# A change to a kernel

A Trainium2 kernel in raw Bass. Each change is traced through the code before it is run; then its result is given, and at the end why.

## The inputs

From the reference program:

~~~python
D_MODEL = 1024
BATCH = 1
SEQ = 1024
DEPTH = 2
DEC_BATCH = 1
DEC_SEQ = 64
PAST_LEN = 256
CHUNK = 64
MIX_W = D_MODEL
W_A = MIX_W // 2
W_B = MIX_W - W_A
HD_A = 64
N_HEADS_A = W_A // HD_A
N_KV_A = 2
N_IDX = 4
IDX_DIM = 64
MAX_TOPK = 256
HD_B = 128
N_HEADS_B = W_B // HD_B
Q_BLOCK = 128
ROPE_THETA = 10000.0
EPS = 1e-6
IDX_SCALE = (IDX_DIM ** -0.5) * (N_IDX ** -0.5)
IN_SIZES = (W_A, N_KV_A * HD_A, N_KV_A * HD_A, W_A,
            N_IDX * IDX_DIM, IDX_DIM, N_IDX,
            W_B, W_B, W_B, W_B)
IN_W = sum(IN_SIZES)
kernel_name = 'hymba_dsa_retention_stream_step'
_drawn_inputs = setup_inputs
def setup_inputs(seed: int = 0) -> dict:
    key = jax.random.key(seed)
    ks = jax.random.split(key, 16)
    f32 = jnp.float32
    D = D_MODEL
    return {
        'x_prompt': jax.random.normal(ks[0], (BATCH, SEQ, D), f32),
        'x_sample': jax.random.normal(ks[1], (DEC_BATCH, DEC_SEQ, D), f32),
        'cache_k_a': jax.random.normal(ks[2], (DEPTH, DEC_BATCH, PAST_LEN, N_KV_A, HD_A), f32),
        'cache_v_a': jax.random.normal(ks[3], (DEPTH, DEC_BATCH, PAST_LEN, N_KV_A, HD_A), f32),
        'cache_kidx_a': jax.random.normal(ks[4], (DEPTH, DEC_BATCH, PAST_LEN, IDX_DIM), f32),
        'state_s_b': 0.5 * jax.random.normal(ks[5], (DEPTH, DEC_BATCH, N_HEADS_B, HD_B, HD_B), f32),
        'c_prompt': jax.random.normal(ks[6], (BATCH, D), f32),
        'c_sample': jax.random.normal(ks[7], (DEC_BATCH, D), f32),
        'w_ada': 0.5 * (D ** -0.5) * jax.random.normal(ks[8], (DEPTH, D, 3 * D), f32),
        'b_ada': 0.02 * jax.random.normal(ks[9], (DEPTH, 3 * D), f32),
        'g_pre': 1.0 + 0.05 * jax.random.normal(ks[10], (DEPTH, D), f32),
        'w_in': (D ** -0.5) * jax.random.normal(ks[11], (DEPTH, D, IN_W), f32),
        'w_out': (MIX_W ** -0.5) * jax.random.normal(ks[12], (DEPTH, MIX_W, D), f32),
        'g_post': 1.0 + 0.05 * jax.random.normal(ks[13], (DEPTH, D), f32),
    }
def setup_inputs(seed=0):
    import zlib
    import numpy as np
    out = dict(_drawn_inputs(seed))
    spreads = {}
    factors = {}
    for name, (base, spread) in spreads.items():
        noise = np.random.default_rng([zlib.crc32(name.encode()), seed]).standard_normal(out[name].shape)
        drawn = base * np.exp(spread * noise) if base else spread * noise
        out[name] = __import__('jax').numpy.asarray(drawn.astype(out[name].dtype))
    for name, factor in factors.items():
        out[name] = (out[name] * factor).astype(out[name].dtype)
    return out
~~~

## The kernel

This version passes the check below. Parts that the changes do not touch are left out, as marked.

~~~python
from contextlib import ExitStack
import numpy as np
import concourse.bass as bass
from concourse import mybir
ALU = mybir.AluOpType
ACT = mybir.ActivationFunctionType
F32 = mybir.dt.float32
F32R = mybir.dt.float32r
BF16 = mybir.dt.bfloat16
I32 = mybir.dt.int32
P = 128
D = 1024
KT = D // P
DEPTH = 2
SEQ = 1024
DEC = 64
PAST = 256
PT_ = SEQ // P
NT = PT_ + 1
SAMPLE = PT_
# ... lines 21 to 38 left out
NCH = len(KIND)
STEPS = DEPTH * NCH * NT
RET0, GATE, ATT0, OUT0, OUT1 = 1, 5, 6, 8, 9
# ... lines 42 to 53 left out
def step_of(l, c, t):
    return (l * NCH + c) * NT + t
def lct(g):
    return g // (NCH * NT), g // NT % NCH, g % NT
# ... lines 58 to 86 left out
SCORE_COLS = score_offset(NT)
# ... lines 88 to 103 left out
    for g, last in ((i + 1, False), (i + 2, True)):
# ... lines 105 to 178 left out
    before = sum(n for k, n in ADA_QUOTA.items() if k < g)
# ... lines 180 to 199 left out
    turns, logits = ["vec"], []
# ... lines 201 to 235 left out
RAWS = 3
# ... lines 237 to 280 left out
    def wait_taken(self, eng, key):
        slot, turn = self.place(key)
        eng.wait_ge(self.taken[slot], turn + 1)
# ... lines 284 to 287 left out
class Stores:
    def __init__(self, sem):
        self.sem, self.issued = sem, 0
    def add(self, dma):
        dma.then_inc(self.sem, 16)
        self.issued += 16
# ... lines 294 to 296 left out
def build(nc, x_prompt, x_sample, cache_k_a, cache_v_a, cache_kidx_a, state_s_b, c_prompt, c_sample,
# ... lines 298 to 301 left out
    with ExitStack() as ctx:
        def sb(name, shape, dt=F32):
            return ctx.enter_context(nc.sbuf_tensor(name, shape, dt))
        def sem(name):
            return ctx.enter_context(nc.semaphore(name))
        ret_dram = nc.dram_tensor("ret_dram", (NT, P, 512), F32, kind="Internal").ap()
        att_dram = nc.dram_tensor("att_dram", (NT, P, 512), F32, kind="Internal").ap()
# ... lines 309 to 320 left out
        U = sb("U", [P, 6016])
# ... lines 322 to 330 left out
        pre_scale = sb("pre_scale", [P, DEPTH, KT, 2])
        pre_shift = sb("pre_shift", [P, DEPTH, KT, 2])
        post_gate = sb("post_gate", [P, DEPTH, KT, 2])
# ... lines 334 to 388 left out
        gate_rows = [U[:, 4096:5120], probsT_more[:, 1024:2048]]
        y1 = [U[:, 5120:5632], probs_last[:, 0:512]]
        y0 = score[:, 0:SCORE_COLS].rearrange("p (t n) -> p t n", t=NT)
# ... lines 392 to 405 left out
        proj = [bank("proj0"), bank("proj1")]
# ... lines 407 to 409 left out
        ada_banks = proj + logit_banks
# ... lines 411 to 440 left out
        proj_taken = sem("proj_taken")
# ... lines 442 to 456 left out
        pv_done = sem("pv_done")
        out_full = sem("out_full")
        out_taken = sem("out_taken")
        ret_out = sem("ret_out")
        gate_scaled = sem("gate_scaled")
# ... lines 462 to 467 stand in the diff
        input_rooted = sem("input_rooted")
        diagonal_ready = sem("diagonal_ready")
        masks_done = sem("masks_done")
        last_squared = sem("last_squared")
        dve_done = sem("dve_done")
# ... lines 473 to 482 left out
        turns = Ring(turn_banks, TURN_AT, turn_full, turn_taken)
# ... lines 484 to 496 left out
        def x_slot(n):
            return n % 3
        def x_before(n):
            return [m for m in range(n) if x_slot(m) == x_slot(n)]
        def xt(n):
            return third_input if n < NT and x_slot(n) == 2 else xt_slots[x_slot(n)]
# ... lines 503 to 508 left out
        def wait_x(eng, n):
            eng.wait_ge(x_landed[x_slot(n)], 16 * (len(x_before(n)) + 1))
# ... lines 511 to 543 left out
        def _(sp):
            def load_x(src_p, src_s, n, t):
                if t == SAMPLE:
                    sp.dma_start(xt(n)[0:DEC, :], src_s).then_inc(x_landed[x_slot(n)], 16)
                else:
                    sp.dma_start(xt(n), src_p).then_inc(x_landed[x_slot(n)], 16)
# ... lines 550 to 553 left out
            def load_raw(n):
# ... lines 555 to 557 left out
                dst = w_raw[:, n % RAWS, :]
                l, c, k = s // KT // NCH, s // KT % NCH, s % KT
                src = w_in[l, k * P:(k + 1) * P, :]
                if KIND[c] == "idx":
                    dma = sp.dma_start(dst[:, 0:324], src[:, Q_I:Q_B])
                elif KIND[c] == "ret":
                    part = src[:, Q_B:G_END].rearrange("p (s h n) -> p s h n", s=4, h=NHB)
                    dma = sp.dma_start(dst.rearrange("p (s n) -> p s n", s=4), part[:, :, c - RET0, :])
                elif KIND[c] == "gate":
                    dma = sp.dma_start(dst, src[:, G_A:Q_I])
                elif KIND[c] == "att":
                    n_ = c - ATT0
                    sp.dma_start(dst[:, 0:256], src[:, 256 * n_:256 * (n_ + 1)]).then_inc(raw_landed[n % RAWS], 16)
                    kv = src[:, K_A:G_A].rearrange("p (s h n) -> p s h n", s=2, h=NKV)
                    dma = sp.dma_start(dst[:, 256:384].rearrange("p (s n) -> p s n", s=2), kv[:, :, n_, :])
                else:
                    a = (c - OUT0) * 512
                    dma = sp.dma_start(dst, w_out[l, k * P:(k + 1) * P, a:a + 512])
# ... lines 576 to 598 left out
            for dst, src in ((cos_b, t_cos_b), (sin_b, t_sin_b), (causal, t_causal)):
                sp.dma_start(dst[:], src).then_inc(tables_landed, 16)
# ... lines 601 to 610 left out
            x_stores = [Stores(s) for s in x_stored]
            for i in range(-1, STEPS + 2):
                while raw < len(RAW) and i + 2 < STEPS and RAW[raw] in \
                        [("w", weight_slice(g)) for g in (i + 1, i + 2) if g < STEPS]:
# ... lines 615 to 622 left out
                if kind(i) in ("idx", "att"):
# ... lines 624 to 627 left out
                    if kind(i) == "idx":
                        dst = ki_prompt[l, 0, t * P:(t + 1) * P, :] if t < SAMPLE else ki_sample[l, 0]
                    else:
                        h = c - ATT0
                        dst = k_prompt[l, 0, t * P:(t + 1) * P, h, :] if t < SAMPLE else k_sample[l, 0, :, h, :]
                        blk = t if t < SAMPLE else SAMPLE_BLOCK
                        vdst = v_prompt[l, 0, t * P:(t + 1) * P, h, :] if t < SAMPLE else v_sample[l, 0, :, h, :]
                        value_stores.add(sp.dma_start(vdst, values[0:n, h, blk, :]))
                    key_stores[ROPE[i] % 2].add(sp.dma_start(dst, src[0:n, :]))
                if kind(i + 1) in ("idx", "att") and lct(i + 1)[2] == 2:
# ... lines 638 to 645 left out
                    if kind(i + 1) == "att":
                        sp.wait_ge(proj_taken, i + 2)
# ... lines 648 to 650 left out
                if kind(i + 1) == "ret" and lct(i + 1)[2] == 4:
                    l, c, _ = lct(i + 1)
                    if c > RET0:
                        sp.wait_ge(out_full, RET[i + 1] // NT * NT)
                        logits.wait_taken(sp, ("kv", step_of(l, c - 1, SAMPLE)))
# ... lines 656 to 659 left out
                if kind(j) == "ret" and lct(j)[2] in (SAMPLE - 1, SAMPLE):
                    l, c, t = lct(j)
                    logits.wait_taken(sp, ("kv", j))
                    dst = s_prompt if t < SAMPLE else s_sample
                    state_stores.add(sp.dma_start(dst[l, 0, c - RET0], state_out[:, int(t == SAMPLE), :]))
                j = i - 3
                if roots_ret(i - 1) is not None:
# ... lines 667 to 670 left out
                    ret_stores.add(sp.dma_start(ret_dram[t - 2:t + 1, :, a:a + P].rearrange("t p n -> p t n"),
                                                o_raw[:, o:o + 3, :]))
                if kind(i) == "gate":
                    l, c, t = lct(i)
                    sp.wait_ge(proj_taken, i + 1)
                    gate_stores[t % 2].add(sp.dma_start(gates_dram[t], gate_a[:, t % 2, :]))
                if kind(i - 3) == "att":
# ... lines 678 to 681 left out
                    if t < SAMPLE:
                        att_stores[n % 2].add(sp.dma_start(att_dram[t, :, a:a + 256], att_out[:, n % 2, :]))
                    else:
                        dst = att_dram[t, :, a:a + 256].rearrange("p (s n) -> p s n", n=P)[:, :, 0:DEC]
                        src = att_out[:, n % 2, 0:P].rearrange("p (s n) -> p s n", n=DEC)
                        att_stores[n % 2].add(sp.dma_start(dst, src))
# ... lines 688 to 706 left out
                if 0 <= g < STEPS and lct(g)[1] == OUT0:
# ... lines 708 to 711 left out
                        sp.wait_ge(mix_low_ready, l * NT + t)
                    sp.dma_start(by_slice(mixed[0], t), by_slice(att_dram[t], t)).then_inc(mixed_landed[0], 16)
                    if t:
                        turns.wait_full(sp, ("mix", l, t - 1, 1))
                    sp.dma_start(mixed[1], ret_dram[t]).then_inc(mixed_landed[1], 16)
# ... lines 717 to 728 stand in the diff
                    x_stores[x_slot(n)].wait(sp)
                    m = x_before(n)[-1]
                    m = min(m, DEPTH * NT - 1)
                    if turned_raw(m // NT, m % NT):
                        turns.wait_full(sp, ("h", m // NT, m % NT, 1))
# ... lines 734 to 742 left out
            for st in (value_stores, ret_stores, state_stores, *att_stores, *gate_stores, *key_stores, *x_stores):
                st.wait(sp)
        @block.tensor
        def _(pe):
# ... lines 747 to 750 left out
            def ada_columns(out, row):
                for q in range(4):
                    ins = nc.tensor.matmul(out[:, 2 * q:2 * q + 2], row[:, q * P:(q + 1) * P], cols[:, 4, 0:2],
# ... lines 754 to 760 left out
            def project(g, quarter):
# ... lines 762 to 770 left out
                if quarter == 0:
                    if g >= 2:
                        pe.wait_ge(proj_taken, g - 1)
                per = KT // QUARTERS
                for k in range(quarter * per, (quarter + 1) * per):
# ... lines 776 to 778 left out
                    out = proj[g % 2][:, 0:w]
# ... lines 780 to 887 left out
            pe.wait_ge(rows_landed, 16 * (4 + 3 * DEPTH))
            nv_rows = 2 * KT + DEPTH * 40
# ... lines 890 to 893 left out
            def turn_input(l, t):
                pe.wait_ge(diagonal_ready, diagonal_ordinal(l, t) + 1)
                n = tokens(t)
                for u in (0, 1):
                    key = ("h", l, t, u)
                    turns.wait_free(pe, key)
                    for b in range(4):
                        k = 4 * u + b
                        ins = nc.tensor.matmul(turns.bank(key)[:, b * P:(b + 1) * P],
                                               xt(l * NT + t)[0:n, k * P:(k + 1) * P], diagonal(l, t)[0:n, :],
# ... lines 904 to 926 left out
            for i in range(-1, STEPS + 2):
                for q in range(QUARTERS):
                    if i + 1 < STEPS:
# ... lines 930 to 938 left out
                    if q == group_quarter(i) and 0 <= i < STEPS and ada_group(i) is not None:
# ... lines 940 to 963 left out
                if gate_spread(i):
                    l, s = gate_spread(i)
                    pe.wait_ge(mods_ready, 1)
                    for u in (0, 1):
                        key = ("gg", l, s, u)
                        turn(key, [post_gate[:, l, 4 * u + b, s:s + 1].to_broadcast([P, P]) for b in range(4)])
        @block.scalar
        def _(act):
            for dst, src in ((ident, t_ident), (cols, t_cols)):
                act.dma_start(dst[:], src).then_inc(rows_landed, 16)
# ... lines 974 to 977 left out
            for l in range(DEPTH):
# ... lines 979 to 983 left out
            nv_rows = 2 * KT + DEPTH * 40
# ... lines 985 to 988 left out
            turns.take(nc.scalar.activation(vec[:, 0:nv_rows], turns.bank("vec")[:, 0:nv_rows], ACT.Copy), "vec")
            squared = []
            def square(src, total, signal, value, dump):
                if squared:
                    act.wait_ge(*squared[-1])
                nc.scalar.activation(dump, src, ACT.Square, scale=D ** -0.5, accum_out=total).then_inc(signal, 1)
                squared.append((signal, value))
            def split_weights(s):
# ... lines 997 to 1002 left out
                nc.scalar.activation(w_hi[:, s % WS, 0:w], w_raw[:, n % RAWS, 0:w], ACT.Copy).then_inc(w_hi_ready, 1)
            def split_hidden(l, t):
                if l:
                    act.wait_ge(proj_done, step_of(l - 1, OUT1, t) + 1)
                for u in (0, 1):
                    turns.wait_taken(act, ("h", l, t, u))
                    nc.scalar.activation(high_half(t, u), by_slice(xn(l, t)[:, u * 512:(u + 1) * 512], t),
                                         ACT.Copy).then_inc(h_hi_ready, 1)
            def take_projection(g):
                l, c, t = lct(g)
                act.wait_ge(proj_done, g + 1)
                src = proj[g % 2]
                if kind(g - 1) == "idx" and kind(g) == "ret":
                    act.wait_ge(proj_taken, g)
                if t == SAMPLE:
# ... lines 1018 to 1021 left out
                    nc.scalar.activation(sample_low[:, 0:w], src[DEC:P, 0:w], ACT.Copy).then_inc(low_copied, 1)
                    act.wait_ge(sample_summed, g // NT + 1)
                if kind(g) in ("idx", "ret", "att"):
# ... lines 1025 to 1029 left out
                    dst = rows[:, ro % 4, :]
                if kind(g) == "idx":
# ... lines 1032 to 1035 left out
                    if t == SAMPLE:
                        nc.scalar.activation(w_idx[0:DEC, t % 4, :], src[0:DEC, 320:324], ACT.Copy, scale=IDX_SCALE)
                        nc.scalar.activation(w_idx[DEC:P, t % 4, :], src[0:DEC, 320:324], ACT.Copy,
                                             scale=IDX_SCALE).then_inc(index_weights_ready, 1)
                    else:
                        nc.scalar.activation(w_idx[:, t % 4, :], src[:, 320:324], ACT.Copy,
                                             scale=IDX_SCALE).then_inc(index_weights_ready, 1)
                elif kind(g) == "ret":
# ... lines 1044 to 1050 left out
                    nc.scalar.activation(dst[:, 0:384], src[:, 0:384], ACT.Copy).then_inc(proj_taken, 1)
                elif kind(g) == "gate":
# ... lines 1053 to 1056 left out
                    nc.scalar.activation(gate_a[:, t % 2, :], src[:], ACT.Silu).then_inc(proj_taken, 1)
                elif kind(g) == "att":
                    blk = t if t < SAMPLE else SAMPLE_BLOCK
                    nc.scalar.activation(values[:, c - ATT0, blk, :], src[:, 320:384], ACT.Copy)
                    nc.scalar.activation(dst[:, 0:320], src[:, 0:320], ACT.Copy).then_inc(proj_taken, 1)
                else:
                    half = c - OUT0
                    if half == 0:
                        dst = y0[:, t, :]
                        if t == 0:
                            act.wait_ge(neg_ready, heads_through(g - 3))
                    else:
                        dst = y1[t % 2]
                        if t >= 2:
# ... lines 1071 to 1077 stand in the diff
            def square_x(n):
                t = n % NT
                for u in (0, 1):
                    src = xt(n)[:, u * 512:(u + 1) * 512]
                    square(src.rearrange("p (k n) -> p k n", n=P) if n < NT else src, squares[:, t + XLAG, 1, u:u + 1], x_squared, 2 * n + u + 1,
                           h_lo[:, 4 * u:4 * u + 4, (SAMPLE - 1) * P:SAMPLE * P] if n < NT else square_dump)
            def take_turn(g):
# ... lines 1085 to 1087 left out
                if kind(g) == "ret":
# ... lines 1089 to 1091 left out
                    turns.take(nc.scalar.activation(qkT[:, r % 3, :], src[:, 0:256], ACT.Copy), ("q", g))
# ... lines 1093 to 1096 left out
                    nc.scalar.activation(k_dec[:, r % 2, :], turned[:, ROPE[g] % 2, P:2 * P], ACT.Copy,
# ... lines 1098 to 1103 left out
                if t < SAMPLE:
                    nc.scalar.activation(queries[:, HILO[g] % 2], each, ACT.Copy)
                elif kind(g) == "idx":
                    nc.scalar.activation(queries[:, HILO[g] % 2].rearrange("p h (c n) -> p h c n", n=DEC),
                                         each[:, :, 0:DEC].unsqueeze(2).to_broadcast([P, 2, 2, DEC]), ACT.Copy)
                else:
                    nc.scalar.activation(queries[:, HILO[g] % 2, 0, :].rearrange("p (h n) -> p h n", n=DEC),
                                         each[:, :, 0:DEC], ACT.Copy)
                ring.take(nc.scalar.activation(keys[:, blk * P:(blk + 1) * P], src[:, 256:384], ACT.Copy), ("q", g))
            def take_cache(g):
# ... lines 1114 to 1117 left out
                turns.take(nc.scalar.activation(keys[:, SAMPLE_KEYS:SAMPLE_KEYS + PAST],
                                                turns.bank(("cache", g))[:, 0:PAST], ACT.Copy), ("cache", g))
            def take_probs(n):
                g, h = head(n)
                for p, (a, m) in enumerate(att_parts(g)):
# ... lines 1123 to 1127 left out
                    turns.take(nc.scalar.activation(probsT[2 * (u % 2) + h % 2][:, h // 2, 0:m], turns.bank(key)[:, 0:m],
                                                    ACT.Copy), key)
            def copy_out(g):
# ... lines 1131 to 1134 left out
                nc.scalar.activation(out_T[:, 0:w], out_bank[:, 0:w], ACT.Copy).then_inc(out_taken, 1)
# ... lines 1136 to 1178 left out
            def late(g):
                if kind(g) == "ret":
# ... lines 1181 to 1184 left out
                    nc.scalar.activation(o_raw[:, r % 6, :], out_bank[:, 0:P], ACT.Copy,
                                         scale=cols[:, 0, lct(g)[1] - RET0:lct(g)[1] - RET0 + 1]).then_inc(out_taken, 1)
            relu_count = [0]
            def copy_group(n):
                grp = FIRST_GROUPS[n]
                act.wait_ge(ada_used, KT * (n + 1))
                nc.scalar.activation(ada_rows[grp], ada_banks[grp][:], ACT.Copy).then_inc(ada_rows_ready, 1)
            def split_half(u):
                turns.wait_taken(act, ("h", 0, 0, u))
                nc.scalar.activation(high_half(0, u), by_slice(xn(0, 0)[:, u * 512:(u + 1) * 512], 0),
                                     ACT.Copy).then_inc(h_hi_ready, 1)
# ... lines 1196 to 1212 left out
            for i in range(-1, STEPS + 2):
                if i < 0:
                    split_hidden(0, 1)
                if i + 1 < STEPS:
                    if weight_slice(i + 1) is not None:
                        split_weights(weight_slice(i + 1))
                for q in range(QUARTERS):
                    if q == 0:
                        late(i - 2)
                        if 0 <= i < STEPS and tested_bit(i) is not None:
                            test_bit(i)
                    if q == QUARTERS - 1 and mixed_turn(i):
                        l, t = mixed_turn(i)
                        act.wait_ge(proj_done, step_of(l, OUT0 - 1, t) + 1)
                        act.wait_ge(mixed_landed[0], 16 * (l * NT + t + 1))
                        nc.scalar.activation(high_half(t, 0), by_slice(mixed[0], t), ACT.Copy).then_inc(mix_hi_ready, 1)
                        key = ("mix", l, t, 1)
                        turns.wait_full(act, key)
                        nc.scalar.activation(high_half(t, 1), by_slice(turns.bank(key)[:], t),
                                             ACT.Copy).then_inc(mix_hi_ready, 1)
# ... lines 1233 to 1240 left out
                    if q == TURN_QUARTER and last_residual(i):
                        l = lct(i)[0] - 1
                        act.wait_ge(x_new, l * NT + SAMPLE + 1)
                        square_x(x_ordinal(l, SAMPLE))
                if i + 1 < STEPS and ada_group(i + 1) is not None:
# ... lines 1246 to 1251 left out
                    nc.scalar.activation(ada_row(n), spare[:], ACT.Copy).then_inc(ada_copied, 1)
# ... lines 1253 to 1259 left out
                if kind(i) == "out" and lct(i)[1] == OUT1 and lct(i)[0] + 1 < DEPTH:
                    l, c, t = lct(i)
                    if t < SAMPLE:
                        act.wait_ge(x_new, l * NT + t + 1)
# ... lines 1264 to 1280 left out
        def _(pool):
# ... lines 1282 to 1301 left out
            def gate_retained(g):
                r = RET[g]
                a, b = r % 6 - 2, r % 9 - 2
                unit = ret_units.pop(0)
                pool.wait_ge(rstd_ready, unit + 1)
# ... lines 1307 to 1311 left out
                nc.gpsimd.tensor_tensor(o_raw[:, a:a + 3, :], o_raw[:, a:a + 3, :], gate_b[:, b:b + 3, :],
                                        ALU.mult).then_inc(ret_out, 1)
            def input_diagonal(l, t):
# ... lines 1315 to 1317 left out
                nc.gpsimd.tensor_scalar(input_mean[:, s, :], q[:, 0:1], q[:, 1:2], EPS, ALU.add,
                                        ALU.add).then_inc(input_summed, 1)
# ... lines 1320 to 1325 left out
                nc.gpsimd.tensor_scalar(diagonal(l, t), ident[:], input_root[:, s, :], None,
                                        ALU.mult).then_inc(diagonal_ready, 1)
            nc.gpsimd.memset(silu_c, 0.0).then_inc(ada_zeroed, 1)
            def norm_x(l, t):
# ... lines 1330 to 1336 left out
                nc.gpsimd.tensor_scalar(xn(l, t), xt(n), rstd[:, (roots[0] - 1) % 2, 1:2], None,
                                        ALU.mult).then_inc(xn_ready, 1)
            nc.gpsimd.memset(minus_half[:], -0.5).then_inc(consts_set, 1)
            pool.wait_ge(consts_set, 1)
            pool.wait_ge(rows_landed, 16 * (4 + 3 * DEPTH))
# ... lines 1342 to 1376 left out
        def _(dve):
            done = [0]
            last = [None]
            def do(ins):
                ins.then_inc(dve_done, 1)
                done[0] += 1
                last[0] = (dve_done, done[0])
                return done[0]
            def signal(ins, sem_, value):
                ins.then_inc(sem_, 1)
                last[0] = (sem_, value)
# ... lines 1388 to 1391 left out
            def fence():
                if last[0] is not None:
                    dve.wait_ge(*last[0])
# ... lines 1395 to 1408 left out
            def root(unit, col):
                return rstd[:, unit % 2, col:col + 1]
            def rope(g):
# ... lines 1412 to 1422 left out
                else:
                    dve.wait_ge(proj_taken, g + 1)
# ... lines 1425 to 1428 left out
                ins = nc.vector.tensor_tensor(by_sin[:, 0:w].rearrange("p (h s n) -> p h s n", s=2, n=half),
# ... lines 1430 to 1445 left out
            def weigh_relus(g, q):
                t = lct(g)[2]
                dst = scores(t)
                parts = key_parts(valid_keys(t))
                for h, p in dots_at(g + 1, q):
# ... lines 1451 to 1458 left out
                    else:
                        dve.wait_ge(relu_used, weighed[p])
                        ins = nc.vector.scalar_tensor_tensor(acc, src, w, acc, ALU.mult, ALU.add)
# ... lines 1462 to 1473 left out
            def count_pass(n):
# ... lines 1475 to 1488 left out
                if b == 0:
                    do(nc.vector.tensor_scalar(rej[:, 0:ND], cnt[:, 0:ND], float(TOPK), -1.0, ALU.is_lt, ALU.mult))
                    fence()
                    do(nc.vector.tensor_scalar(cand[:, 0:ND], rej[:, 0:ND], 1 << 30, None, ALU.bitwise_xor))
                else:
                    do(nc.vector.tensor_scalar(rej[:, 0:ND], cnt[:, 0:ND], float(TOPK), float(1 << (31 - b)),
                                               ALU.is_lt, ALU.mult))
                    fence()
                    do(nc.vector.scalar_tensor_tensor(cand[:, 0:ND], rej[:, 0:ND], (1 << (31 - b)) >> 1, cand[:, 0:ND],
                                                      ALU.bitwise_xor, ALU.bitwise_xor))
            def settle_bit(g):
# ... lines 1500 to 1502 left out
                for t in ON_ACT:
                    at, most = slice(COLUMN[t], COLUMN[t] + 1), float(valid_keys(t) - 2 * TOPK)
                    if b == 0:
                        do(nc.vector.tensor_scalar(rej[:, at], cnt[:, at], most, -1.0, ALU.is_gt, ALU.mult))
                    else:
                        do(nc.vector.tensor_scalar(rej[:, at], cnt[:, at], most, float(bit), ALU.is_gt, ALU.mult))
                fence()
                for t in ON_ACT:
# ... lines 1511 to 1513 left out
                    else:
                        ins = nc.vector.scalar_tensor_tensor(cand[:, at], rej[:, at], bit >> 1, cand[:, at],
                                                             ALU.bitwise_xor, ALU.bitwise_xor)
                    signal(ins, bit_settled, tests_before(l, b, t) + 1)
            def settle_value(t):
# ... lines 1519 to 1521 left out
                fence()
                do(nc.vector.tensor_scalar(above[:, 0:n], s, at, 0.0, ALU.is_gt, ALU.add, accum_out=more))
                fence()
                do(nc.vector.tensor_scalar(up, more, float(TOPK), None, ALU.is_ge))
                fence()
                do(nc.vector.tensor_scalar(sign, up, -2.0, 1.0, ALU.mult, ALU.add))
                do(nc.vector.tensor_scalar(outside[:, 0:n], above[:, 0:n], up, -HUGE, ALU.not_equal, ALU.mult))
                fence()
                do(nc.vector.scalar_tensor_tensor(inside[:, 0:n], s, sign, outside[:, 0:n], ALU.mult, ALU.add))
                fence()
                do(nc.vector.tensor_reduce(best, inside[:, 0:n], mybir.AxisListType.X, ALU.max))
                fence()
                do(nc.vector.tensor_tensor(at, best, sign, ALU.mult))
            def finish_mask(t, sample_step):
# ... lines 1536 to 1539 left out
                fence()
                do(nc.vector.tensor_scalar(le, s, at, 0.0, ALU.is_le, ALU.add, accum_out=ties[:, 0:1]))
                do(nc.vector.tensor_scalar(eq, s, at, BIG, ALU.is_equal, ALU.mult))
                fence()
                do(nc.vector.tensor_scalar(ties[:, 1:2], ties[:, 0:1], float(TOPK) - extra(t) - n, BIG, ALU.add, ALU.mult))
                do(nc.vector.tensor_tensor_scan(od, eq, eq, 0.0, ALU.add, ALU.max))
                if sample_step is not None:
                    sum_sample(sample_step)
                fence()
                do(nc.vector.scalar_tensor_tensor(eq, od, ties[:, 1:2], eq, ALU.is_le, ALU.mult))
                fence()
                if t == SAMPLE:
                    do(nc.vector.memset(mask(t)[:, n:blocks_of(t)[1] * P], -BIG))
                signal(nc.vector.scalar_tensor_tensor(mask(t)[:, 0:n], le, -BIG, eq, ALU.mult, ALU.add),
                       masks_done, lct_masks[0] + 1)
                lct_masks[0] += 1
            def retain(g):
# ... lines 1557 to 1563 left out
                take(logits, nc.vector.scalar_tensor_tensor(attm[:, r % 2, :], logits.bank(("att", g))[:, 0:P],
                                                            cols[:, 1, h:h + 1], causal[:], ALU.mult, ALU.mult),
# ... lines 1566 to 1570 left out
                else:
# ... lines 1572 to 1583 left out
                    ins = nc.vector.scalar_tensor_tensor(after, before, keep, kv, ALU.mult, ALU.add)
                take(logits, ins, ("kv", g))
            def measure_retained(g):
# ... lines 1587 to 1589 left out
                do(nc.vector.bn_stats(bn6[:, r % 6, :], o_raw[:, r % 6, :]))
                fence()
                do(nc.vector.bn_aggr(mean_var[:, r % 6, :], bn6[:, r % 6, :]))
                if t % 3 == 2:
                    a = r % 6 - 2
                    fence()
                    to_roots(nc.vector.tensor_scalar(means[:, means_slot(), 0:3],
                                                                   mean_var[:, a:a + 3, 1], EPS, None, ALU.add))
            def row_maxima(g, q):
                t = lct(g)[2]
                parts = att_parts(g)
                for h, p in dots_at(g + 1, q):
# ... lines 1602 to 1606 left out
                    if p:
                        fence()
# ... lines 1609 to 1611 left out
                    take(att_logits, nc.vector.tensor_tensor_reduce(
                        probs[n % 4][:, a:a + m], att_logits.bank(key)[:, 0:m], mask(t)[:, a:a + m], 1.0,
                        row_max[:, n % 4, p - 1:p] if p else LOWEST, ALU.add, ALU.max, row_max[:, n % 4, p:p + 1]), key)
                    if p == len(parts) - 1:
                        fence()
                        signal(nc.vector.tensor_scalar(neg_max[:, n % 4:n % 4 + 1], row_max[:, n % 4, p:p + 1],
                                                       -ATT_SCALE, None, ALU.mult), neg_ready, n + 1)
            def scale_gate(g):
                n, heads = ATT[g], heads_of(g)
                dve.wait_ge(probs_ready, heads_through(g))
                do(nc.vector.reciprocal(inv_sum[:, 0:heads], row_sum[:, n % 3, 0:heads]))
                dve.wait_ge(gate_landed[n % 2], 16 * sum(GROUP // heads_of(k) for k in ATT if ATT[k] % 2 == n % 2 and k <= g))
                fence()
                gate = gate_in[:, n % 2, 0:HD * heads].rearrange("p (h e) -> p h e", e=HD)
                signal(nc.vector.tensor_tensor(gate, gate, inv_sum[:, 0:heads].unsqueeze(2).to_broadcast([P, heads, HD]),
                                               ALU.mult), gate_scaled, n + 1)
            def finish_attention(g):
# ... lines 1629 to 1633 left out
                take(turns, nc.vector.tensor_tensor(att_out[:, n % 2, 0:w], turns.bank(("o", g))[:, 0:w], out_T[:, 0:w],
                                                    ALU.mult), ("o", g))
            def take_hidden(l, t, halves=(0, 1)):
# ... lines 1637 to 1639 left out
                else:
                    dve.wait_ge(half_ready, halves[-1] + 1)
                if turned_raw(l, t) and t >= xns(l):
                    dve.wait_ge(h_lo_ready, hidden_half(l, t - xns(l), 1) + 1)
                for u in halves:
                    key = ("h", l, t, u)
                    turns.wait_full(dve, key)
                    for b in range(4):
                        k = 4 * u + b
                        ins = nc.vector.tensor_scalar(xn(l, t)[:, k * P:(k + 1) * P], turns.bank(key)[:, b * P:(b + 1) * P],
                                                      pre_scale[:, l, k, s:s + 1], pre_shift[:, l, k, s:s + 1],
                                                      ALU.mult, ALU.add)
                        if b < 3:
                            do(ins)
                    take(turns, ins, key)
            def lower_mixed(l, t):
                dve.wait_ge(mix_hi_ready, hidden_half(l, t, 0) + 1)
                signal(nc.vector.tensor_tensor(low_half(t, 0), by_slice(mixed[0], t), high_half(t, 0).bitcast(F32),
                                               ALU.subtract), mix_low_ready, l * NT + t + 1)
                key = ("mix", l, t, 1)
                dve.wait_ge(mix_hi_ready, hidden_half(l, t, 1) + 1)
                take(turns, nc.vector.tensor_tensor(low_half(t, 1), by_slice(turns.bank(key)[:], t),
                                                    high_half(t, 1).bitcast(F32), ALU.subtract), key)
            def sum_sample(g):
                w = WIDTH[g // NT % NCH]
# ... lines 1665 to 1687 stand in the diff
            def both(ap):
                return ap.to_broadcast([P, KT, 2])
            def modulate(l, src, a, what, dst):
                sums = src[:, 2 * a:2 * a + 2 * KT].rearrange("p (k s) -> p k s", s=2)
                return nc.vector.tensor_tensor(dst[:, l], sums, both(column(l, 0)[:, what * KT:(what + 1) * KT, :]), ALU.add)
            def modulate_group(n):
# ... lines 1694 to 1696 left out
                dst = (pre_shift, pre_scale, post_gate)[what][:, l, k:k + 4, :]
                bias = column(l, 0)[:, what * KT + k:what * KT + k + 4, :].to_broadcast([P, 4, 2])
                turns.wait_full(dve, key)
                fence()
                take(turns, nc.vector.tensor_reduce(
                    ada_sums[:], turns.bank(key)[:].rearrange("p (k g n) -> p k n g", g=4, n=32)[:, :, 0:2, :],
                    mybir.AxisListType.X, ALU.add), key)
                fence()
                do(nc.vector.tensor_tensor(dst, ada_sums[:], bias, ALU.add))
            def take_group(i):
                if 0 <= i < STEPS and ada_group(i) is not None:
                    modulate_group(ada_group(i))
                    if ada_group(i) == len(ADA_GROUPS) - 1:
                        fence()
                        do(nc.vector.scalar_tensor_tensor(pre_scale[:, 1], pre_scale[:, 1], 1.0, both(column(1, 1)),
                                                          ALU.add, ALU.mult))
                        do(nc.vector.tensor_tensor(post_gate[:, 0], post_gate[:, 0], both(column(0, 2)), ALU.mult))
                        signal(nc.vector.tensor_tensor(post_gate[:, 1], post_gate[:, 1], both(column(1, 2)), ALU.mult),
# ... lines 1715 to 1721 left out
            def modulate_half(u):
                k = slice(4 * u, 4 * u + 4)
                dve.wait_ge(ada_turned, 2 * u + 2)
                for what, dst in ((0, pre_shift), (1, pre_scale)):
                    at = 16 * what + 8 * u
                    bias = column(0, 0)[:, what * KT + 4 * u:what * KT + 4 * u + 4, :].to_broadcast([P, 4, 2])
                    ins = nc.vector.tensor_tensor(dst[:, 0, k, :],
                                                  out_bank[:, at:at + 8].rearrange("p (k s) -> p k s", s=2), bias, ALU.add)
                    if what == 1 and u == 1:
                        signal(ins, out_taken, 1)
                    else:
                        do(ins)
                fence()
                signal(nc.vector.scalar_tensor_tensor(pre_scale[:, 0, k, :], pre_scale[:, 0, k, :], 1.0,
                                                      column(0, 1)[:, k, :].to_broadcast([P, 4, 2]),
                                                      ALU.add, ALU.mult), half_ready, u + 1)
# ... lines 1738 to 1741 left out
            take_hidden(0, 1)
            dve.wait_ge(tables_landed, 16 * 3)
            kept = []
            for i in range(-1, STEPS + 2):
                if roots_first(i):
# ... lines 1747 to 1752 stand in the diff
                    unit = mean_squares(t, lo, hi)
                for l, t in hidden_turns(i - 1):
                    if l and kind(i) != "idx":
                        take_hidden(l, t)
                if kind(i) != "idx":
# ... lines 1758 to 1762 left out
                if 0 <= j < STEPS and tested_bit(j) is not None:
                    settle_bit(j)
                for q in range(QUARTERS):
                    if q == 0 and kind(i) in ("idx", "ret", "att"):
                        rope(i)
                    if q == 0:
# ... lines 1769 to 1774 stand in the diff
                            take_hidden(l, t, (q,))
                    if kind(j) == "idx":
                        weigh_relus(j, q)
                    if kind(j) == "ret" and q == 1:
# ... lines 1779 to 1787 left out
                if mixed_turn(i):
                    lower_mixed(*mixed_turn(i))
                if kind(i) == "idx":
                    take_group(i)
                behind = passes_here[half:]
# ... lines 1793 to 1798 stand in the diff
                kept = []
                if kind(i + 1) == "ret" and lct(i + 1)[2] == SAMPLE:
                    behind, kept = behind[:2], behind[2:]
                for n in behind[1:]:
                    count_pass(n)
                if 0 <= j < STEPS and settled_tile(j) is not None:
                    settle_value(settled_tile(j))
                if kind(j) in ("ret", "gate"):
                    if final_tile(j) is not None:
                        finish_mask(final_tile(j), i + 2 if lct(i + 2)[2] == SAMPLE else None)
                        if final_tile(j) == SEARCHED[0]:
                            for t in range(SEARCHED[0]):
                                do(nc.vector.memset(mask(t), 0.0))
                                fence()
                                do(nc.vector.memset(mask(t)[0:CHUNK, (t + 1) * P - CHUNK:(t + 1) * P], -BIG))
# ... lines 1814 to 1819 stand in the diff
    ang = np.arange(SEQ, dtype=np.float32)[:, None] * inv.astype(np.float32)[None, :]
    cos, sin = (f(ang).astype(np.float32) for f in (np.cos, np.sin))
    return [np.ascontiguousarray(cos.reshape(PT_, P, half).transpose(1, 0, 2)),
            np.ascontiguousarray(np.stack([-sin, sin], 1).reshape(PT_, P, 2, half).transpose(1, 0, 2, 3))]
def decay_columns():
# ... lines 1825 to 1837 left out
OUTS = [(1, SEQ, D), (1, DEC, D),
        (DEPTH, 1, SEQ, NKV, HD), (DEPTH, 1, SEQ, NKV, HD), (DEPTH, 1, SEQ, HD), (DEPTH, 1, NHB, P, P),
        (DEPTH, 1, DEC, NKV, HD), (DEPTH, 1, DEC, NKV, HD), (DEPTH, 1, DEC, HD), (DEPTH, 1, NHB, P, P)]
# ... lines 1841 to 1855 left out
~~~

## The check

Each version is built for the chip and then run in the instruction-level simulator with its race detector on. The run must end, and the outputs must be finite and agree with the reference within bounds. A version can fail by a data race, a semaphore race, a deadlock, NaN or inf, wrong values, a read of memory that it has not written, or a refusal by the build. The simulator fills memory that was never written with NaN and refuses most reads of bytes that still belong to an earlier tile.

## Change 1, to the kernel above

~~~diff
--- before.py
+++ after.py
@@ -462,6 +462,7 @@
         mix_low_ready = sem("mix_low_ready")
         y_squared = sem("y_squared")
         x_new = sem("x_new")
+        x_half = sem("x_half")
         x_squared = sem("x_squared")
         xn_ready = sem("xn_ready")
         input_summed = sem("input_summed")
@@ -717,12 +718,16 @@
                 if kind(i) == "out" and lct(i)[1] == OUT1:
                     l, c, t = lct(i)
                     n = x_ordinal(l, t)
-                    sp.wait_ge(x_new, l * NT + t + 1)
                     if l == DEPTH - 1:
                         dst = y_prompt[0, t * P:(t + 1) * P, :] if t < SAMPLE else y_sample[0]
                     else:
                         dst = x_dram[t] if t < SAMPLE else x_dram[t, 0:DEC, :]
                     src = xt(n) if t < SAMPLE else xt(n)[0:DEC, :]
+                    if i == STEPS - 1:
+                        sp.wait_ge(x_half, 1)
+                        x_stores[x_slot(n)].add(sp.dma_start(dst[:, 0:512], src[:, 0:512]))
+                        dst, src = dst[:, 512:1024], src[:, 512:1024]
+                    sp.wait_ge(x_new, l * NT + t + 1)
                     x_stores[x_slot(n)].add(sp.dma_start(dst, src))
                 for l, t in residual_loads(i):
                     n = x_ordinal(l, t)
@@ -1071,7 +1076,6 @@
                             act.wait_ge(x_new, l * NT + t - 1)
                     if g == STEPS - 1:
                         square(src[:], squares[:, t, 0, half:half + 1], last_squared, 1, square_dump)
-                        nc.scalar.activation(dst, src[:], ACT.Copy).then_inc(proj_taken, 1)
                     else:
                         nc.scalar.activation(dst, src[:], ACT.Copy)
                         square(src[:], squares[:, t, 0, half:half + 1], proj_taken, g + 1, square_dump)
@@ -1665,23 +1669,34 @@
                 dve.wait_ge(low_copied, g // NT + 1)
                 out = proj[g % 2][0:DEC, 0:w]
                 signal(nc.vector.tensor_tensor(out, out, sample_low[:, 0:w], ALU.add), sample_summed, g // NT + 1)
+            def gate_output(l, t, halves=(0, 1)):
+                s, last = int(t == SAMPLE), step_of(l, OUT1, t) == STEPS - 1
+                row, y = gate_rows[s], y1[t % 2]
+                if not last:
+                    dve.wait_ge(proj_taken, step_of(l, OUT1, t) + 1)
+                turns.wait_taken(dve, ("gg", l, s, 0))
+                turns.wait_taken(dve, ("gg", l, s, 1))
+                if 0 in halves:
+                    fence()
+                    do(nc.vector.tensor_tensor(y0[:, t, :], y0[:, t, :], row[:, 0:512], ALU.mult))
+                if 1 in halves:
+                    do(nc.vector.tensor_tensor(y, proj[(STEPS - 1) % 2][:] if last else y, row[:, 512:1024], ALU.mult))
             def add_residual(l, t, unit, parts=(0, 1)):
                 n = x_ordinal(l, t)
-                s = int(t == SAMPLE)
-                x, row, y = xt(n), gate_rows[s], y1[t % 2]
+                x, y = xt(n), y1[t % 2]
                 if 0 in parts:
-                    dve.wait_ge(proj_taken, step_of(l, OUT1, t) + 1)
-                    turns.wait_taken(dve, ("gg", l, s, 0))
-                    turns.wait_taken(dve, ("gg", l, s, 1))
                     dve.wait_ge(rstd_ready, unit + 1)
-                    do(nc.vector.scalar_tensor_tensor(y0[:, t, :], y0[:, t, :], root(unit, 0), row[:, 0:512],
-                                                      ALU.mult, ALU.mult))
-                    do(nc.vector.scalar_tensor_tensor(y, y, root(unit, 0), row[:, 512:1024], ALU.mult, ALU.mult))
                     wait_x(dve, n)
                     fence()
-                    do(nc.vector.tensor_tensor(x[:, 0:512], x[:, 0:512], y0[:, t, :], ALU.add))
+                    ins = nc.vector.scalar_tensor_tensor(x[:, 0:512], y0[:, t, :], root(unit, 0), x[:, 0:512],
+                                                         ALU.mult, ALU.add)
+                    if step_of(l, OUT1, t) == STEPS - 1:
+                        signal(ins, x_half, 1)
+                    else:
+                        do(ins)
                 if 1 in parts:
-                    signal(nc.vector.tensor_tensor(x[:, 512:1024], x[:, 512:1024], y, ALU.add), x_new, l * NT + t + 1)
+                    signal(nc.vector.scalar_tensor_tensor(x[:, 512:1024], y, root(unit, 0), x[:, 512:1024],
+                                                          ALU.mult, ALU.add), x_new, l * NT + t + 1)
             def column(l, which):
                 a = 2 * KT + 40 * l + (0, 24, 32)[which]
                 return vec[:, a:a + (24, 8, 8)[which]].unsqueeze(2)
@@ -1747,6 +1762,7 @@
                     l, t, lo, hi = roots_first(i)
                     if lo == 0:
                         if i == STEPS - 1:
+                            gate_output(l, t, (0,))
                             dve.wait_ge(last_squared, 1)
                         else:
                             dve.wait_ge(proj_taken, i + 1)
@@ -1769,6 +1785,7 @@
                         for n in kept + passes_here[:half]:
                             count_pass(n)
                     if q == 0 and last_residual(i):
+                        gate_output(lct(i)[0] - 1, SAMPLE)
                         add_residual(lct(i)[0] - 1, SAMPLE, unit)
                     if i >= 0 and kind(i) == "idx" and q < 2:
                         for l, t in hidden_turns(i - 1):
@@ -1793,6 +1810,7 @@
                 for n in behind[:1]:
                     count_pass(n)
                 if i + 1 == STEPS - 1:
+                    gate_output(DEPTH - 1, SAMPLE - 1)
                     add_residual(DEPTH - 1, SAMPLE - 1, unit, (0,))
                 if i + 1 < STEPS and lct(i + 1)[2] == SAMPLE and kind(i + 1) != "gate":
                     sum_sample(i + 1)
@@ -1814,6 +1832,8 @@
                 if roots_first(i):
                     l, t, lo, hi = roots_first(i)
                     if not last_residual(i + 1):
+                        if i != STEPS - 2:
+                            gate_output(l, t, (1,) if i == STEPS - 1 else (0, 1))
                         add_residual(l, t, unit, (1,) if i + 1 == STEPS - 1 else (0, 1))
 def rope_tables(half):
     inv = np.float32(10000.0) ** (-np.arange(half, dtype=np.float32) * np.float32(2.0) / np.float32(2 * half))
~~~

### Trace

1. Hunks in order.
 - A semaphore `x_half` is added.
 - SP, OUT1 branch: the `x_new` wait moves below the dst/src choice. At i = STEPS-1 it waits `x_half` 1, stores columns 0:512, narrows dst/src to 512:1024, then waits `x_new` and stores.
 - ACT, g = STEPS-1: the Copy into y1 and its `proj_taken` increment are gone, while the square with `last_squared` stays.
 - DVE: new `gate_output` multiplies y0 and y1 by gate_rows. For the last step the y1 half reads `proj[(STEPS-1) % 2]`.
 - DVE: `add_residual` now does y*root + x in one instruction per half, and the first half signals `x_half` at the last step.
 - DVE calls: halves (0,) at the start of i = STEPS-1; both halves at `last_residual` q 0; both for t = 7 at i = STEPS-2; and in the tail call either (1,) or both, skipped at STEPS-2.

2. Numbers. DEPTH = 2, NT = 9, and OUT1 = 9 is the last chunk, so NCH = 10 and STEPS = 180. The last step is g = 179 = (l 1, c 9, t 8), bank proj[1]. y1[8 % 2] is y1[0]. The x ordinal comes from a left-out function; its slot is one of three.

3. Does anybody still need `proj_taken` = 180? It now stops at 179. PE waits g-1, at most 178. SP waits i+1 for gate or i+2 with i+1 of kind att, both below OUT. DVE `rope` runs for idx/ret/att only. `roots_first` waits i+1 only when i is not 179. `gate_output` skips the wait when `last`. At t = 7 it waits step_of(1, 9, 7)+1 = 179, which step 178 supplies. No printed wait asks for 180.

4. Has y0[:, 8, :] been written when `gate_output(l, t, (0,))` runs at i = 179 with no proj_taken wait? ACT writes it at step 170, by the Copy ahead of the square that raises proj_taken to 171. DVE has already executed the wait for 179 in `gate_output(DEPTH - 1, SAMPLE - 1)` at i = 178. ACT is strict FIFO and the square follows the Copy, as in the y0 path of every other tile. The wait for 179 lies eight steps later than the one needed, so this read is covered.

5. The PSUM read of proj[1] is the new access. Its writers and readers at step 179 are: PE; ACT `sample_low` from rows 64:128; DVE `sum_sample` in rows 0:64, signalling `sample_summed`; then the ACT square after `act.wait_ge(sample_summed, ...)`, signalling `last_squared`. DVE reads the bank in `gate_output(l, t, (1,))` at the tail of i = 179. Its wait `dve.wait_ge(last_squared, 1)` stands at the head of the same iteration, under `lo == 0`. `roots_first` is left out, but the i == STEPS-1 branch sits inside `lo == 0` and serves that step alone. With it, the ACT read is complete, so the bank collision that the Trainium skill's PSUM page describes, reads against reads included, does not arise. The DVE in-place sum is also ordered: sample_summed, then the square, then last_squared.

6. Could PE write proj[1] later? Projection goes to `proj[g % 2]` and g = 180 is excluded by `if i + 1 < STEPS`. The ada banks use it during startup. The bank stays untouched after step 179 on the printed lines.

7. Operand rules. The multiply has one PSUM input (fp32, 512 columns, one bank) and one SBUF input, with SBUF output; VectorE allows one tensor from PSUM. Rows 64:128 hold the low product, so they are written and finite. `scalar_tensor_tensor` with a [P,1] root and all start partitions 0 is a form the removed lines used too.

8. Is y1[0] free for the DVE write at 179? ACT's last write to it is step 177 (t = 6), whose proj_taken 178 was waited. The DVE reads of t = 6 precede in program order, with fences at t = 7 between. ACT no longer writes it at 179.

9. Same-engine read after write. The VectorE page warns that a later DVE op may read stale data without a semaphore. Ordinary tile: y0 product `do`, y product `do`, then in `add_residual` part 0 `fence()` waits on the y product's dve_done count, so both products are complete. The root is covered by the `rstd_ready` wait. At i = 178: both products, part 0 with its fence, then part (1,) at the tail; y was behind that fence. At i = 179: half 0 early, half 1 at the tail, then parts (0, 1) with a fence. Each half is gated exactly once.

10. Tile coverage. For i = 178 the tail skips `gate_output` and the earlier call did it. Layer 0 t = 8 (i = 89): `not last_residual(90)` is false, so the tail is skipped and i = 90, q 0 calls gate then add. Other OUT1 tiles gate at the tail, the last one (i = 179) only its half 1, with half 0 gated early. No double multiplication and no omission.

11. Does the earlier `wait_taken` for ("gg", 1, 1, u) at the head of i = 179 deadlock? PE builds the rows in `gate_spread(i)`, whose schedule is left out. It would need the spread to depend on DVE work inside iteration 179. No printed line shows that, and the layer 0 counterpart at q 0 of i = 90 already demands its rows by then. This remains the small unseen risk.

12. SP. The x_half signal comes from the first instruction on x[:, 0:512], and the DMA reads only those columns in rows 0:64, while DVE writes columns 512:1024: disjoint. y_sample[0] is 64 x 1024, so both slices match 64 x 512. DVE's path to x_half needs the x load, issued earlier, and nothing SP issues after this wait, so there is no cycle.

13. Two stores in flight share x_stored[slot]. The DMA page warns of partial counts from that. `Stores.add` raises issued by 32 and the only remaining printed wait is the final `st.wait(sp)` on the total, which no partial set can meet. Reloads of the slot are over.

14. x_new still means both halves: it sits on the second instruction of a FIFO engine after `do(ins)` or `signal(ins, x_half, 1)`. For the last store only columns 512:1024 hang on it. After x_half, `last` moves on to x_new, so any later fence is on the newest instruction.

15. Arithmetic: x + root*(y*gate) equals the old product up to rounding in fp32.

16. Weighing. The riskiest access is DVE reading proj[1], closed by `dve.wait_ge(last_squared, 1)` ahead of it. The left-out gate_spread and roots_first keep some doubt. The forecast is that the version will pass.

Verdict before the run: it passes the check (chance of passing: 88 in 100).

### Result

The version passed the check. It also gave the right result on a Trainium2 chip.

## Why change 1 passed

A near version failed with a data race:

~~~text
PsumBankConflict: PSUM bank conflict (core 0): DVE READ(proj1) and the earlier Activation READ(proj1) both use PSUM bank 1, partitions 0-31, and nothing orders them: the earlier instruction is Activation instruction #1563 and engine DVE is only synchronized with Activation instructions through #1562.
Prior Instruction I-16033 : ACT Activation wait:S[proj_taken]>=179 out=[dt.bfloat16@rows_set:[[3072, 128], [1, 512]], dt.float32@squares_set+33:[[44, 128], [1, 1]]] in=[dt.float32@proj1_set:[[512, 128], [1, 512]], 0, 0.03125, 0] func=ActivationFunctionType.Square  update:S[last_squared]++1
[cut]
~~~

From that version to this one:

~~~diff
--- before.py
+++ after.py
@@ -1670,5 +1670,5 @@
                 out = proj[g % 2][0:DEC, 0:w]
                 signal(nc.vector.tensor_tensor(out, out, sample_low[:, 0:w], ALU.add), sample_summed, g // NT + 1)
-            def gate_output(l, t):
+            def gate_output(l, t, halves=(0, 1)):
                 s, last = int(t == SAMPLE), step_of(l, OUT1, t) == STEPS - 1
                 row, y = gate_rows[s], y1[t % 2]
@@ -1677,7 +1677,9 @@
                 turns.wait_taken(dve, ("gg", l, s, 0))
                 turns.wait_taken(dve, ("gg", l, s, 1))
-                fence()
-                do(nc.vector.tensor_tensor(y0[:, t, :], y0[:, t, :], row[:, 0:512], ALU.mult))
-                do(nc.vector.tensor_tensor(y, proj[(STEPS - 1) % 2][:] if last else y, row[:, 512:1024], ALU.mult))
+                if 0 in halves:
+                    fence()
+                    do(nc.vector.tensor_tensor(y0[:, t, :], y0[:, t, :], row[:, 0:512], ALU.mult))
+                if 1 in halves:
+                    do(nc.vector.tensor_tensor(y, proj[(STEPS - 1) % 2][:] if last else y, row[:, 512:1024], ALU.mult))
             def add_residual(l, t, unit, parts=(0, 1)):
                 n = x_ordinal(l, t)
@@ -1761,5 +1763,5 @@
                     if lo == 0:
                         if i == STEPS - 1:
-                            gate_output(l, t)
+                            gate_output(l, t, (0,))
                             dve.wait_ge(last_squared, 1)
                         else:
@@ -1831,6 +1833,6 @@
                     l, t, lo, hi = roots_first(i)
                     if not last_residual(i + 1):
-                        if i + 1 < STEPS - 1:
-                            gate_output(l, t)
+                        if i != STEPS - 2:
+                            gate_output(l, t, (1,) if i == STEPS - 1 else (0, 1))
                         add_residual(l, t, unit, (1,) if i + 1 == STEPS - 1 else (0, 1))
 def rope_tables(half):
~~~

The weak place is the removed Copy. VectorE now reads proj[1] itself, through `proj[(STEPS - 1) % 2][:] if last else y`, and ScalarE still squares out of the same bank. The PSUM page states the rule: two engines must not access one bank and quadrant at once, reads against reads included.

At step 179 `gate_output` skips its `proj_taken` wait, so only `dve.wait_ge(last_squared, 1)` orders the pair. In this version `gate_output(l, t, (0,))` runs ahead of that wait and touches only y0. The half that reads proj[1] is called at the tail of i = 179 with `(1,)`, after the wait.

The near version called `gate_output(l, t)` with both halves just before the wait. Its message names that pair: DVE READ(proj1) against Activation instruction #1563, the Square whose update is `S[last_squared]++1`, with DVE synchronized only through #1562. The `halves` argument and the two changed calls move the read past that increment.

The early y0 half is covered by the wait for 179 at i = 178, above the 171 that step 170 raises. Before the scaled adds, `fence()` in `add_residual` covers both products.

The trace in hindsight. The forecast was right. Step 5 decided it: it found the direct PSUM read, named read against read as a collision and closed it with the `last_squared` wait. The near version's message confirms that this wait is what matters. Step 5 infers from the branch's placement that `roots_first` gives `lo == 0` at 179. Step 10 relies on the left-out `last_residual`, step 11 on `gate_spread`, and step 13's "Reloads of the slot are over" on `residual_loads`. The pass settles these for the simulator, and the chip run gave the right result.

To carry over. When a copy out of PSUM is removed and another engine reads the bank directly, find the completion wait on every remaining reader and writer of that bank, and check that it stands before the new read in program order, even if both only read.
